# A change to a kernel

A Trainium2 kernel in raw Bass. Each change is traced through the code before it is run; then its result is given, and at the end why.

## The inputs

From the reference program:

~~~python
D_MODEL = 1024
BATCH = 1
SEQ = 1024
DEPTH = 1
DEC_BATCH = 8
DEC_SEQ = 4
PAST_LEN = 512
PAGE_SIZE = 128
NSA_HEADS = 8
NSA_KV_HEADS = 2
NSA_GROUP = NSA_HEADS // NSA_KV_HEADS
NSA_HEAD_DIM = 64
NSA_WIDTH = NSA_HEADS * NSA_HEAD_DIM
NSA_KV_WIDTH = NSA_KV_HEADS * NSA_HEAD_DIM
CMP_BLOCK = 32
CMP_STRIDE = 16
CMP_HIDDEN = 2 * NSA_HEAD_DIM
SEL_BLOCK = 64
SEL_TOPN = 16
WINDOW = 512
GLA_HEADS = 4
GLA_KEY_WIDTH = D_MODEL // 2
GLA_VAL_WIDTH = D_MODEL
GLA_DK = GLA_KEY_WIDTH // GLA_HEADS
GLA_DV = GLA_VAL_WIDTH // GLA_HEADS
GLA_GATE_RANK = 16
GLA_GATE_TAU = 16.0
GLA_CHUNK = 32
Q_BLOCK = 128
NORM_EPS = 1e-6
NEG_INF = -1e30
TINY = 1e-30
FORCE_BONUS = 1e4
IN_SIZES = (NSA_WIDTH, 6 * NSA_KV_WIDTH, 3 * NSA_HEADS, NSA_WIDTH, GLA_KEY_WIDTH, GLA_KEY_WIDTH, GLA_VAL_WIDTH, GLA_GATE_RANK, GLA_VAL_WIDTH, 2 * D_MODEL)
D_IN = NSA_WIDTH * 2 + 6 * NSA_KV_WIDTH + 3 * NSA_HEADS + 2 * GLA_KEY_WIDTH + 2 * GLA_VAL_WIDTH + GLA_GATE_RANK + 2 * D_MODEL
~~~

The reference program's inputs, by name, type and shape:

~~~text
x_prompt: float32 [1, 1024, 1024]
x_sample: float32 [8, 4, 1024]
cache_k_cmp: float32 [1, 40, 128, 2, 64]
cache_v_cmp: float32 [1, 40, 128, 2, 64]
cache_k_slc: float32 [1, 40, 128, 2, 64]
cache_v_slc: float32 [1, 40, 128, 2, 64]
cache_k_win: float32 [1, 8, 512, 2, 64]
cache_v_win: float32 [1, 8, 512, 2, 64]
state_gla: float32 [1, 8, 4, 128, 256]
page_table: int32 [8, 4]
norm_g: float32 [1, 1024]
w_in: float32 [1, 1024, 6952]
phi_k_pe: float32 [1, 32, 64]
phi_k_w1: float32 [1, 2048, 128]
phi_k_w2: float32 [1, 128, 64]
phi_v_pe: float32 [1, 32, 64]
phi_v_w1: float32 [1, 2048, 128]
phi_v_w2: float32 [1, 128, 64]
gla_alpha_up: float32 [1, 16, 512]
gla_alpha_b: float32 [1, 512]
gla_norm_g: float32 [1, 256]
w_branch_a: float32 [1, 512, 1024]
w_branch_b: float32 [1, 1024, 1024]
w_out: float32 [1, 1024, 1024]
final_norm_g: float32 [1024]
~~~

## The kernel

This version passes the check below. Parts that the changes do not touch are left out, as marked.

~~~python
from contextlib import ExitStack
import concourse.bass as bass
from concourse import mybir
F32 = mybir.dt.float32
FR = mybir.dt.float32r
I32 = mybir.dt.int32
ALU = mybir.AluOpType
ACT = mybir.ActivationFunctionType
AX = mybir.AxisListType.X
P = 128
D = 1024
KT = D // P
SEQ = 1024
# ... lines 14 to 16 left out
TILES = PT + 1
# ... lines 18 to 20 left out
H, G, R, HD = 8, 2, 4, 64
CB, CS = 32, 16
NCP = (SEQ - CB) // CS + 1
NCS = (PAST + DS - CB) // CS + 1
WIN = 512
GH, DK, DV = 4, 128, 256
# ... lines 27 to 36 left out
def hybrid_step(nc, a, outs):
# ... lines 38 to 47 left out
    def sem(name):
        if name not in sem_names:
            sem_names[name] = spare.pop() if spare else ctx.enter_context(
                nc.semaphore(name if stage == 0 else f"{name}_{stage}"))
        return sem_names[name]
# ... lines 53 to 59 left out
    def at(name, shape, offset, dt=F32):
        return nc.alloc_sbuf_tensor_at(name, shape, dt, offset=SB0 + offset)
    def linker(eng, name):
        s = sem(name)
        def link(ins):
            link_count[name] = link_count.get(name, 0) + 1
            ins.then_inc(s, 1)
            eng.wait_ge(s, link_count[name])
        return link
    with ctx:
        ps = ctx.enter_context(nc.psum_tensor("ps", [P, 8, 512], F32))
        ident = at("ident", [P, P], 0)
        tri = at("tri", [P, P], 512)
        small = at("small", [P, 256], 1024)
        gate = at("gate", [P, TILES, 24], 2048)
# ... lines 75 to 78 left out
        hH_all = at("hH", [P, 3, KT, NF], HH, FR)
        hL_all = at("hL", [P, 3, KT, NF], HH + 33792, FR)
        hH, hL = (tuple(x[:, n, :, :] for n in range(3)) for x in (hH_all, hL_all))
        RING = HH + 67584
# ... lines 83 to 85 left out
        REST = RING + 28672
# ... lines 87 to 95 left out
        rstd = small[:, 32:41]
# ... lines 97 to 106 left out
        NB = 4
# ... lines 108 to 138 left out
        FIRST = len(tiles)
# ... lines 140 to 145 left out
        tiles += [Tile("mb", f, w_cols(w_in, C_MRG + D + P * f)) for f in range(KT)]
# ... lines 147 to 159 left out
        class Ring:
            def __init__(self, tiles, raw, wH, wL, nraw, whole, of=""):
                self.tiles, self.raw, self.wH, self.wL, self.nraw, self.whole, self.of = tiles, raw, wH, wL, nraw, whole, of
            def load(self, eng, c):
                if c >= self.nraw:
                    eng.wait_ge(sem(f"{self.of}w_low"), c - self.nraw + 1)
                self.start(eng, c)
            def start(self, eng, c):
                t = self.tiles[c]
                view = self.raw[:, c % self.nraw, 0:t.kt * t.m].rearrange("p (k c) -> p k c", c=t.m)
                for rows, col, n, src in t.parts:
                    eng.dma_start(view[rows, :, col:col + n], src).then_inc(sem(f"{self.of}w_loaded{c % self.nraw}"), 16)
            def loaded(self, eng, c):
                eng.wait_ge(sem(f"{self.of}w_loaded{c % self.nraw}"),
                            16 * sum(len(t.parts) for t in self.tiles[c % self.nraw:c + 1:self.nraw]))
            def high(self, act, c):
                self.loaded(act, c)
                if c >= 2:
                    self.tile_done(act, c - 2)
                    act.wait_ge(sem(f"{self.of}w_low"), c - 1)
                n = self.tiles[c].kt * self.tiles[c].m
                nc.scalar.activation(self.wH[:, c % 2, 0:n], self.raw[:, c % self.nraw, 0:n], ACT.Copy)\
                    .then_inc(sem(f"{self.of}w_high"), 1)
            def low(self, dve, c):
                dve.wait_ge(sem(f"{self.of}w_high"), c + 1)
                if c >= 2:
                    self.tile_done(dve, c - 2)
                n = self.tiles[c].kt * self.tiles[c].m
                nc.vector.tensor_tensor(self.wL[:, c % 2, 0:n], self.raw[:, c % self.nraw, 0:n],
                                        self.wH[:, c % 2, 0:n].bitcast(F32), ALU.subtract).then_inc(sem(f"{self.of}w_low"), 1)
            def tile_done(self, eng, c):
                if c < self.whole:
                    eng.wait_ge(sem(f"{self.of}f_done"), c + 1)
                else:
                    eng.wait_ge(sem("u_done"), sum(len(t.thirds) for t in self.tiles[self.whole:c + 1]))
            def products(self, c, n, bank, xH, xL, k0=0, k1=KT):
                t = self.tiles[c]
                for k in range(k0, min(k1, t.kt)):
                    for i, (w, x) in enumerate(((self.wH, xH), (self.wH, xL), (self.wL, xH))):
                        mm = nc.tensor.matmul(ps[0:t.m, bank, 0:NF], w[:, c % 2, t.m * k:t.m * k + t.m],
                                              x[n][:, k, :], start=(k == 0 and i == 0),
                                              stop=(k == t.kt - 1 and i == 2))
                return mm
        ring = Ring(tiles, raw, wH, wL, 2, FIRST)
        qT = at("qT", [P, R, TOK], REST)
        kT = at("kT", [P, 2, TOK], REST + 16896)
        vtok = at("vtok", [P, TILES, 256], REST + 25344)
        kcT = at("kcT", [P, 2, TOK], REST + 34560)
        vT = at("vT", [P, 2, TOK], REST + 43008)
        x_all = at("x_all", [P, TILES, D], REST + 51456)
        ktok = at("ktok", [P, TILES, 512], REST + 51456)
        NSTG = 5
# ... lines 212 to 217 stand in the diff
        vc = at("vc", [P, P], REST + 83648)
        kcs = at("kcs", [P, DB, NCS], REST + 84160)
        vcs = at("vcs", [NCS, DB, P], REST + 85152)
        def fm_tile(j):
            return (kcT[:, 0, :], kcT[:, 1, :], kT[:, 0, :], kT[:, 1, :], vT[:, 0, :], vT[:, 1, :])[j]
        def gather_cmp(pool, n):
            if n >= NPG:
                pool.wait_ge(sem("pT_done"), n - NPG + 1)
            src = a[("cache_k_cmp", "cache_v_cmp")[n // DB]].rearrange("o n (s j) g d -> (o n s) (j g d)", j=4)
            pool.indirect_dma_start(pages[:, n % NPG, :], None, src,
                                    bass.IndirectOffsetOnAxis(ap=idx[:, n % DB:n % DB + 1], axis=0))\
                .then_inc(sem(f"page_loaded{n % NPG}"), 16)
        w1 = at("w1", [P, 16, P], REST + 43008)
        w1L = at("w1L", [P, 16, P], REST + 43008, FR)
        w1H = [at("w1Ha", [P, 8, P], RING + 8192, FR), at("w1Hb", [P, 8, P], REST + 96288, FR)]
        bsumw = at("bsumw", [P, P], REST + 79040)
        ones = small[:, 56:57]
        def load_w1(eng, kv):
            eng.dma_start(w1[:, :, :], a[("phi_k_w1", "phi_v_w1")[kv]][0].rearrange("(s p) c -> p s c", p=P))\
                .then_inc(sem("w1_loaded"), 16)
        def w1_high(act, kv):
            act.wait_ge(sem("w1_loaded"), 16 * (kv + 1))
            for j in range(2):
                nc.scalar.activation(w1H[j][:, :, :], w1[:, 8 * j:8 * j + 8, :], ACT.Copy).then_inc(sem("w1_high"), 1)
        def bias_rows(dve, link, kv):
            dve.wait_ge(sem("w1_loaded"), 16 * (kv + 1))
            if kv == 1:
                dve.wait_ge(sem("hid_done"), 1)
            for s in range(16):
                col = pe2[:, kv, s:s + 1]
                if s == 0:
                    ins = nc.vector.tensor_scalar(bsumw[:, :], w1[:, s, :], col, None, ALU.mult)
                else:
                    ins = nc.vector.scalar_tensor_tensor(out=bsumw[:, :], in0=w1[:, s, :], scalar=col, in1=bsumw[:, :],
                                                         op0=ALU.mult, op1=ALU.add)
                link(ins)
            dve.sem_inc(sem("bias_rows"), 1)
        def w1_low(dve, kv):
            for j in range(2):
                dve.wait_ge(sem("w1_high"), 2 * kv + j + 1)
                nc.vector.tensor_tensor(w1L[:, 8 * j:8 * j + 8, :], w1[:, 8 * j:8 * j + 8, :],
                                        w1H[j][:, :, :].bitcast(F32), ALU.subtract).then_inc(sem("w1_low"), 1)
        NU = 3 * NP
        NE = NU - NLATE
        unit = {"pe": 0, "act": 0, "dve": 0, "sp": 0}
        def unit_of(u):
            c, n = todo[u]
            return c, n, tiles[c], 3 - u % 2 if u < NE else 2
        def gated_before(u):
# ... lines 267 to 270 left out
            else:
                eng.wait_ge(sem("f_act"), u + 1)
        def slot_stored(eng, u):
            if u >= NSTG:
                eng.wait_ge(sem(f"p_stored{u % NSTG}"), 16 * (u // NSTG))
        def units(name, count):
            first = unit[name]
            unit[name] = min(NU, first + count)
            return range(first, unit[name])
        def pe_units(pe, count=1):
            for u in units("pe", count):
                c, n, t, bank = unit_of(u)
                if n == t.thirds[0]:
                    pe.wait_ge(sem("w_low"), c + 1)
                if u >= 2:
                    unit_out(pe, u - 2)
                if u >= NE:
                    unit_out(pe, u - 1)
                ring.products(c, n, bank, hH, hL).then_inc(sem("u_done"), 1)
        def act_units(act, count=1):
            for u in units("act", count):
                c, n, t, bank = unit_of(u)
                act.wait_ge(sem("u_done"), u + 1)
                slot_stored(act, u)
                func = ACT.Sigmoid if t.kind in ("za", "zb", "ma", "mb") else ACT.Copy
                nc.scalar.activation(stg[:, u % NSTG, :], ps[:, bank, 0:NF], func,
                                     scale=DK ** -0.5 if t.kind == "gq" else 1.0).then_inc(sem("f_act"), 1)
                if n == t.thirds[-1] and c + 2 < NT:
                    ring.high(act, c + 2)
        def dve_units(dve, count=1):
            for u in units("dve", count):
                c, n, t, bank = unit_of(u)
                if t.kind in ("za", "zb"):
                    dve.wait_ge(sem("f_act"), u + 1)
                    z, x = stg[:, u % NSTG, :], ps[:, bank, 0:NF]
                    if t.kind == "za":
                        ins = nc.vector.tensor_tensor(z, x, z, ALU.mult)
                    else:
                        ins = nc.vector.scalar_tensor_tensor(out=z, in0=x, scalar=gn_col[:, t.i % 2:t.i % 2 + 1], in1=z,
                                                             op0=ALU.mult, op1=ALU.mult)
                    ins.then_inc(sem("f_dve"), 1)
                if n == t.thirds[-1] and c + 2 < NT:
                    ring.low(dve, c + 2)
        def sp_units(sp, count=1):
            for u in units("sp", count):
                c, n, t, bank = unit_of(u)
                if n == t.thirds[0] and c + 3 < NT:
                    ring.load(sp, c + 3)
                unit_out(sp, u)
# ... lines 320 to 327 stand in the diff
        block = joined.enter_context(nc.Block())
        @block.tensor
        def _(pe):
# ... lines 331 to 341 stand in the diff
                if c >= 1:
                    pe.wait_ge(sem("w_low"), c + 1)
                if c >= 2:
                    pe.wait_ge(sem("t_act"), c - 1)
                for n in range(3):
                    mm = ring.products(c, n, 3 * (c % 2) + n, hH, hL)
                    if n < 2:
                        for t in keys_turned(c)[n:n + 1]:
                            turn_keys(t)
# ... lines 351 to 356 stand in the diff
                pe.wait_ge(sem("h_low"), 3)
                ring.products(0, 0, 0, hH, hL, 0, half)
                turn_x(3)
                turn_x(4)
                ring.products(0, 0, 0, hH, hL, half, KT)
                turn_x(5)
                pe.wait_ge(sem("w_low"), 2)
                ring.products(1, 0, 3, hH, hL, 0, half)
                turn_x(6)
# ... lines 366 to 371 stand in the diff
                pe.wait_ge(sem("h_low"), TILES)
                ring.products(1, 1, 4, hH, hL)
                ring.products(0, 2, 2, hH, hL).then_inc(sem("f_done"), 1)
                ring.products(1, 2, 5, hH, hL).then_inc(sem("f_done"), 1)
            def turn_keys(t):
                n = rows_of(t)
                if t == 0:
                    pe.wait_ge(sem("t_act"), NKEY)
                if t >= 1:
                    pe.wait_ge(sem("ktok_copied"), t)
                    pe.wait_ge(sem("v_copied"), t)
                for j in range(6):
                    mm = nc.tensor.transpose(ps[0:n, 6 + j // 4, P * (j % 4):P * (j % 4) + P],
                                             fm_tile(j)[:, P * t:P * t + n], ident[:, :])
                mm.then_inc(sem("tok_done"), 1)
            def turn_gates():
                for t in range(TILES):
                    n = rows_of(t)
                    mm = nc.tensor.transpose(ps[0:n, 7, 24 * t:24 * t + 24], gaT[0:24, P * t:P * t + n],
                                             ident[0:24, 0:24])
                mm.then_inc(sem("gate_done"), 1)
            pe.wait_ge(sem("consts"), 3)
            first_tiles()
            for c in range(2, FIRST):
                tile(c)
            pe.wait_ge(sem("t_act"), FIRST - 1)
            pe_units(pe)
            pe.wait_ge(sem("t_act"), FIRST)
            turn_gates()
            pe.wait_ge(sem("ga_low"), 1)
            pe_units(pe, 8)
        @block.gpsimd
        def _(pool):
            pool.memset(ssq, 1.0).then_inc(sem("consts"), 1)
            for m in (ident, tri):
                pool.memset(m[:, :], 0.0 if m is ident else 1.0).then_inc(sem("consts0"), 1)
            pool.wait_ge(sem("consts0"), 2)
            pool.affine_select(out=ident[:, :], in_=ident[:, :], compare_op=ALU.not_equal, fill=1.0,
                               base=0, pattern=[[-1, P]], channel_multiplier=1).then_inc(sem("consts"), 1)
            pool.affine_select(out=tri[:, :], in_=tri[:, :], compare_op=ALU.is_ge, fill=0.0,
                               base=0, pattern=[[1, P]], channel_multiplier=-1).then_inc(sem("consts"), 1)
            pool.dma_start(ab_col, a["gla_alpha_b"].rearrange("o (k p) -> p (o k)", p=P),
                           allow_slow_non_contiguous=True).then_inc(sem("vectors"), 16)
            pool.dma_start(gn_col, a["gla_norm_g"].rearrange("o (k p) -> p (o k)", p=P),
                           allow_slow_non_contiguous=True).then_inc(sem("vectors"), 16)
            for v, name in enumerate(("phi_k_pe", "phi_v_pe")):
                for par in range(2):
                    pool.dma_start(pe2[HD * par:HD * par + HD, v, :],
                                   a[name][0].rearrange("(s q) d -> q d s", q=2)[par],
                                   allow_slow_non_contiguous=True).then_inc(sem("vectors"), 16)
            pool.dma_start(pt_all, a["page_table"].rearrange("b g -> (b g)").unsqueeze(0)
                           .to_broadcast([P, DB * NPAGES])).then_inc(sem("table"), 16)
            for r in range(R):
                for g in range(G):
                    pool.memset(slope[:, G * r + g:G * r + g + 1], slope_of(r, g)).then_inc(sem("slopes"), 1)
            pool.wait_ge(sem("slopes"), H)
            for g in range(G):
                for r in range(R):
                    pool.memset(qs_col[HD * g:HD * g + HD, r:r + 1], -HD ** -0.5 / slope_of(r, g))\
                        .then_inc(sem("qscales"), 1)
                pool.wait_ge(sem("qscales"), R * (g + 1))
            for q in range(4):
                pool.iota(pbase[32 * q:32 * q + 32, :], pattern=[[0, 1]], base=0,
                          channel_multiplier=1).then_inc(sem("pbase"), 1)
                pool.wait_ge(sem("pbase"), q + 1)
            pool.memset(gS[64:128, :].bitcast(F32), 0.0).then_inc(sem("gS_zero"), 1)
            pool.wait_ge(sem("gS_zero"), 1)
            pool.wait_ge(sem("idx_ready"), 1)
            for n in range(NPG):
                gather_cmp(pool, n)
        @block.vector
        def _(dve):
            link = linker(dve, "dve_link")
            def variance(i):
                t0, t1 = norm_groups[i]
                dve.wait_ge(sem("squares"), t1)
                link(nc.vector.tensor_scalar(rstd[:, t0:t1], ssq[:, t0:t1], 1.0 / D, EPS, ALU.mult, ALU.add))
                dve.sem_inc(sem("var_ready"), 1)
            def normed(i):
                t0, t1 = norm_groups[i]
# ... lines 452 to 480 stand in the diff
            ring.low(dve, 1)
            low_of_h(3)
            variance(4)
            normed(4)
            low_of_h(4)
            variance(5)
            normed(5)
            low_of_h(5)
            low_of_h(6)
            low_of_h(7)
            low_of_h(8)
            dve.wait_ge(sem("table"), 16)
            dve.wait_ge(sem("pbase"), 4)
            for q in range(NPAGES):
                rr = slice(32 * q, 32 * q + 32)
                link(nc.vector.tensor_scalar(
                    idx[rr, :], pt_all[rr, :].rearrange("p (b g) -> p b g", g=NPAGES)[:, :, q],
                    32, None, ALU.mult))
                link(nc.vector.tensor_tensor(idx[rr, :], idx[rr, :], pbase[rr, :].to_broadcast([32, DB]), ALU.add))
            dve.sem_inc(sem("idx_ready"), 1)
            for c in range(FIRST):
                for t in keys_turned(c):
                    n = rows_of(t)
                    dve.wait_ge(sem("tok_done"), t + 1)
                    nc.vector.tensor_copy(ktok[0:n, t, :], ps[0:n, 6, :]).then_inc(sem("ktok_copied"), 1)
                ring.low(dve, c + 2)
            dve.wait_ge(sem("gS_zero"), 1)
            dve.wait_ge(sem("t_act"), FIRST)
            b = 3 * ((FIRST - 1) % 2)
            nc.vector.tensor_tensor(split3(gS[96:112, :]), ps[64:80, b:b + 3, 0:NF],
                                    split3(gS[64:80, :].bitcast(F32)), ALU.subtract).then_inc(sem("ga_low"), 1)
            dve.wait_ge(sem("vectors"), 16 * 6)
            link(nc.vector.memset(ones, 1.0))
            dve_units(dve, 5)
            bias_rows(dve, link, 0)
            w1_low(dve, 0)
            dve_units(dve, 4)
        @block.scalar
        def _(act):
            def squares(i):
                for t in range(*norm_groups[i]):
                    n = rows_of(t)
                    act.wait_ge(sem(f"x_loaded{t}"), 16)
                    if t >= 1:
                        act.wait_ge(sem("squares"), t)
                    nc.scalar.activation(junk1[0:n, 0:D], x_all[0:n, t, :], ACT.Square,
                                         accum_out=ssq[0:n, t:t + 1]).then_inc(sem("squares"), 1)
            def root(i):
                t0, t1 = norm_groups[i]
                act.wait_ge(sem("var_ready"), i + 1)
# ... lines 531 to 543 stand in the diff
            squares(0)
# ... lines 545 to 555 stand in the diff
            ring.high(act, 1)
            high_of_h(3)
# ... lines 558 to 563 stand in the diff
            high_of_h(6)
            high_of_h(7)
            high_of_h(8)
            act.wait_ge(sem("qscales"), H)
            act.wait_ge(sem("gS_zero"), 1)
            for c in range(FIRST):
                for t in keys_turned(c):
                    n = rows_of(t)
                    act.wait_ge(sem("tok_done"), t + 1)
                    nc.scalar.activation(vtok[0:n, t, :], ps[0:n, 7, 0:256], ACT.Copy).then_inc(sem("v_copied"), 1)
                ring.high(act, c + 2)
                t = tiles[c]
                act.wait_ge(sem("f_done"), c + 1)
                if t.kind == "ga":
                    nc.scalar.activation(split3(gS[64:80, :]), ps[64:80, 3 * (c % 2):3 * (c % 2) + 3, 0:NF], ACT.Copy)\
                        .then_inc(sem("ga_high"), 1)
                    nc.scalar.activation(split3(gaT[:, :]), banks(c % 2, 32), ACT.Copy).then_inc(sem("t_act"), 1)
                    continue
                if t.kind == "q":
                    dst, scale = qT[:, t.i, :], qs_col[:, t.i:t.i + 1]
                else:
                    dst, scale = fm_tile(t.i), 1.0
                nc.scalar.activation(split3(dst), banks(c % 2, t.m), ACT.Copy, scale=scale).then_inc(sem("t_act"), 1)
            act_units(act)
            act.wait_ge(sem("gate_done"), 1)
            nc.scalar.activation(gate[:, 0:PT, :], ps[:, 7, 0:24 * PT].rearrange("p (t c) -> p t c", c=24),
                                 ACT.Sigmoid).then_inc(sem("gate_ready"), 1)
            nc.scalar.activation(gate[0:ST, PT, :], ps[0:ST, 7, 24 * PT:24 * PT + 24], ACT.Sigmoid)\
                .then_inc(sem("gate_ready"), 1)
            act_units(act, 4)
            w1_high(act, 0)
            act_units(act, 4)
        @block.sync
        def _(sp):
            def load_x(t):
                src = a["x_prompt"][0, P * t:P * t + P, :] if t < PT else \
# ... lines 600 to 606 stand in the diff
            load_x(3)
            load_x(4)
            ring.load(sp, 1)
            for t in range(5, TILES):
                load_x(t)
            ring.load(sp, 2)
            def store_tokens():
                for j, (pd, sd) in enumerate(((p_kc, s_kc), (p_vc, s_vc), (p_ks, s_ks), (p_kw, s_kw),
                                              (p_vs, s_vs), (p_vw, s_vw))):
                    src, col = (ktok, P * j) if j < 4 else (vtok, P * (j - 4))
                    win = j in (3, 5)
                    t0 = PT - WIN // P if win else 0
                    name = "ktok_stored" if j < 4 else "stored"
                    store(sp, pd[0, 0].rearrange("(t p) g d -> p t (g d)", p=P), src[:, t0:PT, col:col + P], name)
                    if not win:
                        store(sp, sd[0].rearrange("b s g d -> (b s) (g d)"), src[0:ST, PT, col:col + P], name)
                    else:
                        for b in range(DB):
                            store(sp, sd[0, b, WIN - DS:WIN].rearrange("s g d -> s (g d)"),
                                  src[DS * b:DS * b + DS, PT, col:col + P], name)
            for c in range(FIRST):
                ring.load(sp, c + 3)
                if c == 3:
                    for src, dst in ((a["cache_k_win"], s_kw), (a["cache_v_win"], s_vw)):
                        store(sp, dst[0, :, 0:WIN - DS].rearrange("b s g d -> b (s g d)"),
                              src[0, :, DS:WIN].rearrange("b s g d -> b (s g d)"))
            sp.wait_ge(sem("ktok_copied"), TILES)
            sp.wait_ge(sem("v_copied"), TILES)
            load_w1(sp, 0)
            store_tokens()
            sp.wait_ge(sem("gate_ready"), 2)
            sp_units(sp, 9)
        NX, ROW = 4 + G * NB, 33
        xH = at("xH", [P, NX, 8 * ROW], REST + 51200, FR)
        xr = at("xr0", [P, NX, 8 * ROW], REST + 63872)
        xL = at("xL", [P, NX, 8 * ROW], REST + 63872, FR)
        hid = at("hid", [P, 2, 2 * (64 + DB * NCS)], REST + 76544)
        w2 = at("w2", [P, 2, HD], REST + 100384)
        cbias = at("cbias", [P, 2], REST + 81536)
        NS2, NSH = DB * NCS, NB * NCS
        hid_reads = (8, 12, 20, 24)
        def turn_bank(n, par):
            return (6, 4)[n % 2] + par
        @block.tensor
        def _(pe):
            def turn(st):
                for n in range(NB * st, NB * st + NB):
                    pe.wait_ge(sem(f"page_loaded{n % NPG}"), 16 * (n // NPG + 1))
                    if n >= 2:
# ... lines 656 to 749 left out
        def page_of(copy, eng, par, n, name):
            eng.wait_ge(sem("pT_done"), n + 1)
            for g in range(G):
                ins = copy(xr[HD * par:HD * par + HD, 4 + NB * g + n % NB, :].rearrange(
# ... lines 754 to 756 left out
            ins.then_inc(sem("cX_" + name), 1)
# ... lines 758 to 762 left out
        def _(dve):
            link = linker(dve, "dve_link")
            def batches(st):
                if st >= 1:
                    dve.wait_ge(sem("hid_done"), st)
                for n in range(NB * st, NB * st + NB):
                    page_of(nc.vector.tensor_copy, dve, 0, n, "dve")
                    if n % 2 == 1:
                        dve.wait_ge(sem("cX_high"), n // 2 + 1)
                        nc.vector.tensor_tensor(pair(xL, n // 2), pair(xr, n // 2), pair(xH, n // 2).bitcast(F32),
                                                ALU.subtract).then_inc(sem("cX_low"), 1)
                        dve_units(dve)
            def kX_low(kv):
                dve.wait_ge(sem("kX_high"), kv + 1)
                for i in range(2):
                    ins = nc.vector.tensor_tensor(key_part(xL, i), key_part(xr, i), key_part(xH, i).bitcast(F32), ALU.subtract)
                ins.then_inc(sem("kX_low"), 1)
# ... lines 780 to 822 left out
            for g in range(G):
                rows = slice(HD * g, HD * g + HD)
                for r in range(R):
                    ins = nc.vector.tensor_scalar(kc[rows, r, g, 0:NCP], ps[rows, 1, 0:NCP], slope_of(r, g), None,
                                                  ALU.mult)
                ins.then_inc(sem("c2_copied"), 1)
# ... lines 829 to 852 left out
        def _(act):
            copy = lambda dst, src: nc.scalar.activation(dst, src, ACT.Copy)
# ... lines 855 to 864 left out
            def kX_high(kv):
                act.wait_ge(sem("kX_raw"), 8 * (kv + 1))
                for i in range(2):
                    ins = copy(key_part(xH, i), key_part(xr, i))
                ins.then_inc(sem("kX_high"), 1)
# ... lines 870 to 903 left out
            nc.scalar.activation(gS[0:16, :], gS[64:80, :].bitcast(F32), ACT.Copy).then_inc(sem("gS_ready"), 1)
# ... lines 905 to 917 left out
        oTn = at("oTn", [P, R, SEQ], REST + 34560)
        sP = at("sP", [P, G, NBLK * P], REST + 50944)
        dist = at("dist", [P, SEQ + P], REST + 75520)
        stat = at("stat", [P, 96], REST + 80128)
        Qb = at("Qb", [P, DB, 32], REST + 80512)
        cdist = at("cdist", [P, 2, 512], REST + 96288)
        pPT = at("pPT", [P, NPT, G, 512], REST + 100384)
        aupR = at("aupR", [P, GH * DK], RING + 8192)
        aupS = at("aupS", [P, GH * DK], REST + 81600, FR)
# ... lines 927 to 1001 left out
        og = at("og", [P, TILES, GH * DV], HH)
# ... lines 1003 to 1022 left out
        vh = [at("vh0", [P, TILES, DV], 199776), at("vh1", [P, TILES, DV], 70080)]
        gvT = [at("gvT0", [P, 2, TOK], HH), at("gvT1", [P, 2, TOK], 137024), at("gvT2", [P, 2, TOK], 162880)]
        ogs = at("ogs", [P, 2, 2 * DV], 149184)
        S = at("S", [P, 3, DV], 146112)
# ... lines 1027 to 1051 left out
        xr = at("xr", [P, 3, D], 174816)
        yy = at("yy", [P, 3, D], 187104)
        fg = at("fg", [P, D], 199392)
        jk = at("jk", [P, D], 203488)
        fst = small[:, 136:160]
        mixS = at("mixS", [P, KT, 3 * ST], HH + 33792, FR)
        ysum = at("ysum", [ST, D], 132672)
        ogv = og[:, :, :].rearrange("p t (h v) -> p t h v", h=GH)
        gsv, grv = (x.rearrange("p (t h) -> p t h", h=GH) for x in (gss, grs))
        norm_parts = [lambda x: x[:, 0:PT, 0:GH - 1], lambda x: x[:, 0:PT, GH - 1:GH], lambda x: x[0:ST, PT:TILES, :]]
# ... lines 1062 to 1096 left out
        def wo_high(act, j):
            act.wait_ge(wo_sem(j), 16 if j in (5, 6) else 16 * min(j + 1, 6))
            nc.scalar.activation(woH[j // 4][:, :, P * (j % 4):P * (j % 4) + P],
                                 wo_raw(j).rearrange("p (k c) -> p k c", c=P), ACT.Copy).then_inc(sem("wo_high"), 1)
        def wo_low(dve, j):
            dve.wait_ge(sem("wo_high"), j + 1)
            c = slice(P * (j % 4), P * (j % 4) + P)
            nc.vector.tensor_tensor(woL[j // 4][:, :, c], wo_raw(j).rearrange("p (k c) -> p k c", c=P),
                                    woH[j // 4][:, :, c].bitcast(F32), ALU.subtract).then_inc(sem("wo_low"), 1)
# ... lines 1106 to 1195 left out
        def log_sigmoid(dve, link, h):
            dve.wait_ge(sem("log1p_ready"), h + 1)
            zl = zl_of(h)
            link(nc.vector.scalar_tensor_tensor(out=zl[:, :], in0=zl[:, :], scalar=0.0, in1=ls_of(h),
                                                op0=ALU.min, op1=ALU.subtract))
# ... lines 1201 to 1215 left out
        def spans(dve, link, h):
# ... lines 1217 to 1222 left out
            link(tt(d[:, :, 3:12:8], d[:, :, 7:8].to_broadcast([P, PT, 2]), one[:, :, 0:4:3], ALU.mult))
            link(tt(d[:, :, 10:11], d[:, :, 2:3], d[:, :, 12:13], ALU.mult))
        def scaled(dst, src, h, c0, factors):
            n = factors.shape[2]
            return tt(dst, by_chunk(src)[:, :, c0:c0 + n, :], factors.unsqueeze(3).to_broadcast([P, PT, n, CH]), ALU.mult)
        def later_queries(link, h):
# ... lines 1229 to 1231 left out
            scaled(Q2[i][:, :, :].unsqueeze(2), qd[i], h, 3, d[:, :, 9:10]).then_inc(sem("elem_done"), 1)
        def tail_sums(link, h):
# ... lines 1234 to 1236 left out
            tt(seqs_of(kt[i]), seqs_of(ki[i]), ends.to_broadcast([P, DB, DS]), ALU.mult).then_inc(sem("tails_ready"), 1)
# ... lines 1238 to 1272 left out
        def turned(act, h, p):
# ... lines 1274 to 1277 left out
            if j < 4:
                ins = nc.scalar.activation(vh[h % 2][:, 2 * j:2 * j + 2, :],
                                           ps[:, bank, :].rearrange("p (t c) -> p t c", t=2), ACT.Copy)
            else:
                ins = nc.scalar.activation(vh[h % 2][:, PT, :], ps[:, bank, 0:DV], ACT.Copy)
            ins.then_inc(sem("gv_copied"), 1)
        def tail_keys(act, h, j):
            act.wait_ge(sem("w4_done"), 2 * h + j + 1)
            nc.scalar.activation(kt[h % 2][:, 512 * j:512 * j + 512], ps[:, 2 + j, :], ACT.Copy)\
# ... lines 1287 to 1571 left out
        def _(pool):
            link = linker(pool, "pool_link")
            for i in range(PT):
# ... lines 1575 to 1583 left out
                link(nc.gpsimd.tensor_tensor(v, v, slope[:, :].unsqueeze(2).to_broadcast([P, H, 64]), ALU.mult))
# ... lines 1585 to 1635 left out
            link(nc.gpsimd.tensor_copy(tris[:, :], tri[0:ST, 0:ST]))
# ... lines 1637 to 1653 left out
        def _(dve):
# ... lines 1655 to 1657 left out
            wide = lambda ap: ap.unsqueeze(2).to_broadcast([P, H, 64])
            def cmp_score(i):
# ... lines 1660 to 1670 left out
                nc.vector.tensor_tensor(v8(cD[:, i % 2, :]), v8(t), wide(m), ALU.subtract)\
# ... lines 1672 to 1699 left out
            def score(m):
                for p in range(parts_to[m - 1] if m else 0, parts_to[m]):
# ... lines 1702 to 1713 left out
                    b0 = SEQ if br == 1 and nk == 5 and c == 0 else SEQ - P * (nk - c)
                    for g in range(G):
                        low = mcol[:, 2 * (n % 8) + g:2 * (n % 8) + g + 1]
                        if c > 0:
                            dve.wait_ge(sem("scored"), 2 * p + g - 1)
                        nc.vector.tensor_tensor_reduce(
                            sP[:, g, P * (spot[n] + c):P * (spot[n] + c + w)], ps[:, 4 * upper(m) + g, P * f:P * (f + w)],
                            dist[:, b0:b0 + P * w], slope_of(r, g), 3e38 if c == 0 else low, ALU.add, ALU.min, low)\
# ... lines 1722 to 1755 left out
            def z_score(u):
                gp, br = ZU[u]
                low = zmin[u % 2]
# ... lines 1759 to 1761 left out
                if br == 2:
                    nc.vector.tensor_tensor_reduce(zSc[:, gp, :], ps[:, 3, 0:NCS], zcb, 1.0, 3e38, ALU.add, ALU.min, low)\
# ... lines 1764 to 1766 left out
                link(nc.vector.tensor_tensor_reduce(zS[:, 0:PAST], ps[:, 3, :], zb[:, br, 0:PAST], 1.0, 3e38, ALU.add,
                                                    ALU.min, low))
                nc.vector.tensor_tensor_reduce(zS[:, PAST:NK], zN[:, 2 * gp + br, :], znew[:, gp, :], 1.0, low, ALU.add,
                                               ALU.min, low).then_inc(sem("z_scored"), 1)
# ... lines 1771 to 1874 left out
            for a in range(1, M0, 2):
# ... lines 1876 to 1885 left out
                if a == 9:
# ... lines 1887 to 1889 left out
                    nc.vector.tensor_tensor(aupS[0:64, :], aupR[0:64, :], aupS[0:64, :].bitcast(F32), ALU.subtract)
# ... lines 1891 to 1897 left out
        def _(act):
            copy = lambda dst, src: nc.scalar.activation(dst, src, ACT.Copy)
# ... lines 1900 to 2060 left out
        def _(pe):
# ... lines 2062 to 2159 left out
            def turn(p):
# ... lines 2161 to 2166 left out
                for t in range(4 * j, min(4 * j + 4, TILES)):
# ... lines 2168 to 2221 left out
            for n, t in enumerate(order):
# ... lines 2223 to 2232 left out
                if n == TILES - 1:
# ... lines 2234 to 2236 left out
        def _(pool):
# ... lines 2238 to 2241 left out
            def o_rest(r):
                pool.wait_ge(sem("o_high"), r + 1)
                nc.gpsimd.tensor_tensor(oL[:, r, :], oF[:, r, :], oH[:, r, :].bitcast(F32), ALU.subtract)\
                    .then_inc(sem("o_low"), 1)
            def normed(h):
                pool.wait_ge(sem("g_rstd"), 1 if h + 1 < GH else 2)
                nc.gpsimd.tensor_tensor(ogv[:, 0:PT, h, :], ogv[:, 0:PT, h, :],
                                        grv[:, 0:PT, h].unsqueeze(2).to_broadcast([P, PT, DV]), ALU.mult)\
# ... lines 2250 to 2264 left out
        def _(dve):
            link = linker(dve, "dve_link")
            def masked(h, j):
# ... lines 2268 to 2270 left out
                tt(AT[:, 512 * j:512 * j + 512].rearrange("p (t i) -> p t i", t=4),
                   ps[:, j, :].rearrange("p (t i) -> p t i", t=4),
                   tri[:, :].unsqueeze(1).to_broadcast([P, 4, P]), ALU.mult).then_inc(sem("at_copied"), 1)
            def state(h, t):
# ... lines 2275 to 2279 left out
                if t >= 1:
# ... lines 2281 to 2284 left out
                    ins = nc.vector.scalar_tensor_tensor(out=dst, in0=S[:, t % 3, :], scalar=decs[h % 2][:, t, 10:11],
                                                         in1=u, op0=ALU.mult, op1=ALU.add)
                else:
                    ins = nc.vector.tensor_copy(dst, u)
                ins.then_inc(sem("S_ready"), 1)
            def sample(h):
                dve.wait_ge(sem("sA_done"), h + 1)
                link(tt(Km[:, :, :], ps[:, 3, 0:P].unsqueeze(1).to_broadcast([P, 2, P]),
                        bmt[:, :].unsqueeze(2).to_broadcast([P, 2, P]), ALU.mult))
# ... lines 2294 to 2338 left out
            for h in range(1, GH):
# ... lines 2340 to 2373 left out
                if not next1:
                    mring.low(dve, 0)
                    dve.wait_ge(sem("o_high"), R)
                    tt(oL[:, R - 1, :], oF[:, R - 1, :], oH[:, R - 1, :].bitcast(F32), ALU.subtract)\
                        .then_inc(sem("o_low_last"), 1)
                    mring.low(dve, 1)
# ... lines 2380 to 2392 left out
            def low_of_og(f):
                dve.wait_ge(sem("og_high"), f + 1)
                nc.vector.tensor_tensor(ogL[:, f, :], z_of("zb", f)[:, :], ogH[:, f, :].bitcast(F32),
                                        ALU.subtract).then_inc(sem("og_low"), 1)
            dve.wait_ge(sem("g_squares"), variance_after[0])
            variance(1)
            for c in range(KT):
# ... lines 2400 to 2415 left out
                mring.low(dve, c + 2)
            for f in range(KT):
# ... lines 2418 to 2424 left out
                if f + 2 < KT:
                    mring.low(dve, c + 2)
# ... lines 2427 to 2429 left out
                nc.vector.tensor_tensor(mixL[f][:, :], x, mixH[:, f, :].bitcast(F32), ALU.subtract)\
# ... lines 2431 to 2434 left out
            def y_add(n):
# ... lines 2436 to 2445 left out
                if n < TILES - 1:
# ... lines 2447 to 2453 left out
                nc.vector.tensor_scalar(fst[:, 20:21], fst[:, 19:20], 1.0 / D, EPS, ALU.mult, ALU.add)\
                    .then_inc(sem("half_var"), 1)
                dve.wait_ge(sem("y_done"), n + 1)
                nc.vector.tensor_tensor(y[:, 512:D], ps[:, b + 1, :], x[:, 512:D], ALU.add).then_inc(sem("y_added"), 1)
            def y_finish(n):
                m = rows_of(order[n])
                ss, r = fst[0:m, 2 * n:2 * n + 1], fst[0:m, 2 * n + 1:2 * n + 2]
                if n < TILES - 1:
                    dve.wait_ge(sem("y_squared"), n + 1)
                    nc.vector.tensor_scalar(r, ss, 1.0 / D, EPS, ALU.mult, ALU.add).then_inc(sem("y_var"), 1)
                else:
                    dve.wait_ge(sem("y_squared"), n + 2)
                    dve.wait_ge(sem("half_var"), 1)
                    nc.vector.scalar_tensor_tensor(out=r, in0=ss, scalar=1.0 / D, in1=fst[:, 20:21], op0=ALU.mult,
# ... lines 2468 to 2470 left out
                w = D if n < TILES - 1 else 512
                for c in range(0, D, w):
# ... lines 2473 to 2475 left out
            for n in range(TILES):
# ... lines 2477 to 2479 left out
        def _(act):
# ... lines 2481 to 2489 left out
            def output(h, t):
                act.wait_ge(sem("go_done"), ncore * h + t + 1)
                nc.scalar.activation(og[:, t, DV * h:DV * h + DV], ps[:, 6 + t % 2, 0:DV], ACT.Copy)\
# ... lines 2493 to 2500 left out
            def o_high(r):
                act.wait_ge(sem("o_gated"), r + 1)
                act.wait_ge(sem("oS_gated"), r + 1)
                nc.scalar.activation(oH[:, r, :], oF[:, r, :], ACT.Copy).then_inc(sem("o_high"), 1)
            def sample_output(h):
# ... lines 2506 to 2508 left out
                nc.scalar.activation(ogs[:, h % 2, :], ps[:, 6, :], ACT.Copy).then_inc(sem("go_copied"), 1)
# ... lines 2510 to 2512 left out
            for h in range(GH):
# ... lines 2514 to 2526 left out
                for t in range(PT):
# ... lines 2528 to 2536 left out
                    if not next1 and t >= 2:
                        if t < 6:
                            o_high(t - 2)
                        elif t == 7:
                            mring.high(act, 0)
                            mring.high(act, 1)
# ... lines 2543 to 2554 left out
            for h in range(GH):
                nc.scalar.activation(ogv[0:ST, PT, h, :], ogv[0:ST, PT, h, :], ACT.Copy,
                                     scale=grv[0:ST, PT, h:h + 1]).then_inc(sem("sample_normed"), 1)
            for c in range(KT):
                for f in turns[c]:
                    act.wait_ge(sem("og_cut"), 3 * f + 3)
                    nc.scalar.activation(ogH[:, f, :], z_of("zb", f)[:, :], ACT.Copy).then_inc(sem("og_high"), 1)
                mring.high(act, c + 2)
            for f in range(KT):
                if f + 2 < KT:
                    mring.high(act, KT + f + 2)
# ... lines 2566 to 2573 left out
                nc.scalar.activation(mixH[:, f, :], z_of("mb", f)[:, :], ACT.Copy).then_inc(sem("mix_high"), 1)
            act.wait_ge(sem("mix_high"), KT)
            act.wait_ge(sem("ogT_done"), 3 * KT)
            nc.scalar.activation(mixS[:, :, ST:2 * ST], mixH[:, :, SEQ:TOK].bitcast(F32), ACT.Copy)\
# ... lines 2578 to 2589 left out
            for n, t in enumerate(order):
                if t == PT:
# ... lines 2592 to 2594 left out
                    nc.scalar.activation(ysum[:, :], ps[ST:2 * ST, b:b + 2, :].rearrange("p a c -> p (a c)"), ACT.Copy)\
# ... lines 2596 to 2598 left out
                if n < TILES - 1:
                    y_square(yy[0:m, n % 3, :], ss, n + 1)
                else:
                    y_square(yy[:, n % 3, 0:512], fst[:, 19:20], n + 1)
                    y_square(yy[:, n % 3, 512:D], ss, n + 2)
# ... lines 2604 to 2606 left out
        def _(sp):
# ... lines 2608 to 2691 left out
            sp.dma_start(fg[:, :], a["final_norm_g"].unsqueeze(0).to_broadcast([P, D])).then_inc(sem("fg_loaded"), 16)
            for n, t in enumerate(order):
                if n + 3 < TILES:
# ... lines 2695 to 2698 left out
                w = D if n < TILES - 1 else 512
                for c in range(0, D, w):
# ... lines 2701 to 2709 left out
_INS = ["x_prompt", "x_sample", "cache_k_cmp", "cache_v_cmp", "cache_k_slc", "cache_v_slc", "cache_k_win",
        "cache_v_win", "state_gla", "page_table", "norm_g", "w_in", "phi_k_pe", "phi_k_w1", "phi_k_w2",
        "phi_v_pe", "phi_v_w1", "phi_v_w2", "gla_alpha_up", "gla_alpha_b", "gla_norm_g", "w_branch_a",
        "w_branch_b", "w_out", "final_norm_g"]
_OUTS = ([(1, SEQ, D), (DB, DS, D)] + [(1, 1, SEQ, G, HD)] * 4 + [(1, 1, WIN, G, HD)] * 2 + [(1, 1, GH, DK, DV)]
# ... lines 2715 to 2730 left out
~~~

## The check

Each version is built for the chip and then run in the instruction-level simulator with its race detector on. The run must end, and the outputs must be finite and agree with the reference within bounds. A version can fail by a data race, a semaphore race, a deadlock, NaN or inf, wrong values, a read of memory that it has not written, or a refusal by the build. The simulator fills memory that was never written with NaN and refuses most reads of bytes that still belong to an earlier tile.

## Change 1, to the kernel above

~~~diff
--- before.py
+++ after.py
@@ -212,6 +212,7 @@
         stg = at("stg", [P, NSTG, NF], REST + 89248)
         ngb = at("ngb", [P, D], REST + 88320)
         junk1 = at("junk1", [P, D], REST + 92416)
+        grow1 = at("grow1", [1, D], REST + 101152)
         NPG = 4
         pages = at("pages", [P, NPG, 512], REST + 101152)
         kc = at("kc", [P, R, G, 64], REST + 81600)
@@ -320,8 +321,13 @@
                 sp.dma_start(spill_of(t.kind, t.i)[:, NF * n:NF * n + NF], stg[:, u % NSTG, :])\
                     .then_inc(sem(f"p_stored{u % NSTG}"), 16)
         norm_groups = ((0, 1), (1, 2), (2, 3), (3, 5), (5, 7), (7, TILES))
-        def x_bank(t):
-            return 6 - 2 * (t % 2)
+        def x_banks(t):
+            return (6, 7) if t == 0 else (4, 5) if t == 1 else (0, 3) if t == 2 else (4, 5) if t % 2 == 0 else (6, 7)
+        def xT_of(t):
+            b0, b1 = x_banks(t)
+            return ps[:, b0:b1 + 1:b1 - b0, :].rearrange("p b (k c) -> p b k c", c=P)
+        def by_bank(h):
+            return h.rearrange("p (b k) c -> p b k c", b=2)
         def keys_turned(c):
             return range(TILES)[2 * (c - NKEY):2 * (c - NKEY) + 2] if c >= NKEY else range(0)
         joined = ExitStack()
@@ -331,11 +337,10 @@
             def turn_x(t):
                 n = rows_of(t)
                 pe.wait_ge(sem("xn_ready"), t + 1)
-                if t >= 2:
-                    pe.wait_ge(sem("h_low"), t - 1)
-                b = x_bank(t)
+                if t >= 3:
+                    pe.wait_ge(sem("h_low"), t - 2 if t < 5 else t - 1)
                 for k in range(KT):
-                    mm = nc.tensor.transpose(ps[:, b + k // 4, P * (k % 4):P * (k % 4) + n],
+                    mm = nc.tensor.transpose(ps[:, x_banks(t)[k // 4], P * (k % 4):P * (k % 4) + n],
                                              x_all[0:n, t, P * k:P * k + P], ident[0:n, 0:n])
                 mm.then_inc(sem("xT_done"), 1)
             def tile(c):
@@ -351,6 +356,11 @@
                 mm.then_inc(sem("f_done"), 1)
             def first_tiles():
                 half = KT // 2
+                pe.wait_ge(sem("ng_loaded"), 16)
+                for j in range(2):
+                    mm = nc.tensor.matmul(ps[:, 1 + j, :], tri[0:1, :], grow1[:, 512 * j:512 * j + 512],
+                                          start=True, stop=True)
+                mm.then_inc(sem("ng_spread"), 1)
                 for t in range(3):
                     turn_x(t)
                 pe.wait_ge(sem("w_low"), 1)
@@ -366,6 +376,7 @@
                 ring.products(1, 0, 3, hH, hL, half, KT)
                 turn_x(7)
                 pe.wait_ge(sem("h_low"), 6)
+                pe.wait_ge(sem("ng_copied"), 1)
                 ring.products(0, 1, 1, hH, hL, 0, half)
                 turn_x(8)
                 ring.products(0, 1, 1, hH, hL, half, KT)
@@ -452,29 +463,30 @@
                 dve.wait_ge(sem("sd_ready"), i + 1)
                 link(nc.vector.reciprocal(rstd[:, t0:t1], ssq[:, t0:t1]))
                 if i == 0:
-                    dve.wait_ge(sem("ng_loaded"), 16)
+                    dve.wait_ge(sem("ng_spread"), 1)
+                if i == 5:
+                    dve.wait_ge(sem("ng_copied"), 1)
+                g_rows = ps[:, 1:3, :].rearrange("p b c -> p (b c)") if i < 5 else ngb
                 for t in range(t0, t1):
                     n = rows_of(t)
                     nc.vector.scalar_tensor_tensor(out=x_all[0:n, t, :], in0=x_all[0:n, t, :],
-                                                   scalar=rstd[0:n, t:t + 1], in1=ngb[0:n, :],
+                                                   scalar=rstd[0:n, t:t + 1], in1=g_rows[0:n, :],
                                                    op0=ALU.mult, op1=ALU.mult).then_inc(sem("xn_ready"), 1)
             def low_of_h(t):
-                b = x_bank(t)
                 dve.wait_ge(sem("h_high"), t + 1)
                 for x, c, w, off in pieces(t):
-                    ins = nc.vector.tensor_tensor(hL[x][:, :, c:c + w],
-                                                  ps[:, b:b + 2, :].rearrange("p b (k c) -> p (b k) c", c=P)[:, :, off:off + w],
-                                                  hH[x][:, :, c:c + w].bitcast(F32), ALU.subtract)
+                    ins = nc.vector.tensor_tensor(by_bank(hL[x][:, :, c:c + w]), xT_of(t)[:, :, :, off:off + w],
+                                                  by_bank(hH[x][:, :, c:c + w].bitcast(F32)), ALU.subtract)
                 ins.then_inc(sem("h_low"), 1)
             variance(0)
             normed(0)
             variance(1)
             normed(1)
-            low_of_h(0)
             variance(2)
             normed(2)
+            low_of_h(0)
+            ring.low(dve, 0)
             low_of_h(1)
-            ring.low(dve, 0)
             low_of_h(2)
             variance(3)
             normed(3)
@@ -531,13 +543,11 @@
                 act.wait_ge(sem("squares"), t1)
                 nc.scalar.activation(ssq[:, t0:t1], rstd[:, t0:t1], ACT.Sqrt).then_inc(sem("sd_ready"), 1)
             def high_of_h(t):
-                b = x_bank(t)
                 act.wait_ge(sem("xT_done"), t + 1)
                 for x, c, w, off in pieces(t):
-                    ins = nc.scalar.activation(hH[x][:, :, c:c + w],
-                                               ps[:, b:b + 2, :].rearrange("p b (k c) -> p (b k) c", c=P)[:, :, off:off + w],
-                                               ACT.Copy)
+                    ins = nc.scalar.activation(by_bank(hH[x][:, :, c:c + w]), xT_of(t)[:, :, :, off:off + w], ACT.Copy)
                 ins.then_inc(sem("h_high"), 1)
+            act.dma_start(grow1[:, :], a["norm_g"]).then_inc(sem("ng_loaded"), 16)
             act.wait_ge(sem("consts"), 1)
             nc.scalar.activation(rstd[:, TILES - 1:TILES], ssq[:, 0:1], ACT.Sqrt).then_inc(sem("table_ready"), 1)
             act.wait_ge(sem("table_ready"), 1)
@@ -545,11 +555,11 @@
             root(0)
             squares(1)
             root(1)
-            high_of_h(0)
             squares(2)
             root(2)
+            high_of_h(0)
+            ring.high(act, 0)
             high_of_h(1)
-            ring.high(act, 0)
             high_of_h(2)
             squares(3)
             root(3)
@@ -558,6 +568,9 @@
             squares(4)
             root(4)
             high_of_h(4)
+            act.wait_ge(sem("ng_spread"), 1)
+            nc.scalar.activation(ngb[:, :], ps[:, 1:3, :].rearrange("p b c -> p (b c)"), ACT.Copy)\
+                .then_inc(sem("ng_copied"), 1)
             squares(5)
             root(5)
             high_of_h(5)
@@ -600,7 +613,6 @@
                     a["x_sample"].rearrange("b s d -> (b s) d")
                 sp.dma_start(x_all[0:rows_of(t), t, :], src).then_inc(sem(f"x_loaded{t}"), 16)
             load_x(0)
-            sp.dma_start(ngb[:, :], a["norm_g"][0].unsqueeze(0).to_broadcast([P, D])).then_inc(sem("ng_loaded"), 16)
             load_x(1)
             load_x(2)
             ring.load(sp, 0)
~~~

### Trace

1. The diff, hunk by hunk.
- Hunk 1: new tensor `grow1` [1, D] fp32 at REST + 101152, the offset of `pages`.
- Hunk 2: `x_bank` becomes `x_banks(t)`: t=0 (6,7), t=1 (4,5), t=2 (0,3), later even t (4,5), odd t (6,7). New views `xT_of`, `by_bank`.
- Hunk 3: `turn_x` waits `h_low` from t >= 3, with value t-2 for t < 5, else t-1.
- Hunk 4: PE waits `ng_loaded`, runs two K=1 matmuls of `tri[0:1, :]` and `grow1` into banks 1, 2, increments `ng_spread`.
- Hunk 5: PE waits `ng_copied` before `ring.products(0, 1, 1, ...)` into bank 1.
- Hunk 6: `normed(i)` reads the gain from `ps[:, 1:3, :]` for i < 5, from `ngb` for i = 5; DVE order changed.
- Hunk 7: `high_of_h` uses `xT_of`; ACT issues the DMA into `grow1`.
- Hunk 8: ACT order changed.
- Hunk 9: ACT copies `ps[:, 1:3, :]` to `ngb` after `high_of_h(4)`, increments `ng_copied`.
- Hunk 10: the SP broadcast load of `ngb` is removed.

2. Does `grow1` collide with `pages`? It takes 4096 bytes, REST + 101152 to 105247, inside the 8192 bytes of `pages`. It also starts past `junk1`, which ends at 92416 + 4096 = 96512. Pool's gathers follow `pool.wait_ge(sem("idx_ready"), 1)`. DVE raises `idx_ready` long after `dve.wait_ge(sem("ng_spread"), 1)`, the completion of the last read of `grow1`. That chain orders the reuse.

3. Are the spread values right and legal? `pe.wait_ge(sem("consts"), 3)` precedes `first_tiles()`, so both `affine_select`s are complete. With `pattern=[[1, P]], channel_multiplier=-1` and `is_ge`, partition 0 keeps 1.0 in every column. Each output is [128, 512] fp32, one bank, `start=True`, K=1 from partition 0. Only j=1 carries the increment; the Trainium skill, TensorE: Matmul & The Clock Gate, states that matmuls finish in program order, so j=0 is covered. `ng_loaded` has one DMA and one wait at 16.

4. Bank reuse in `turn_x`, TILES = 9 (groups end at `(7, TILES)`, loops reach 8).
- t=0, 1, 2: first use of (6,7), (4,5), (0,3).
- t=3: (6,7), previous user t=0, waits `h_low` >= 1.
- t=4: (4,5), previous t=1, waits 2.
- t=5: (6,7), previous t=3, waits 4.
- t=6: (4,5), previous t=4, waits 5.
- t=8: (4,5), previous t=6, waits 7.
`h_low` = t+1 follows `low_of_h(t)`, which waited `h_high` >= t+1, so both readers are done. `ring.products(0, 0, 0, ...)` into bank 0 follows `pe.wait_ge(sem("h_low"), 3)`, which covers t=2; the products into bank 3 come later still. Every count matches.

5. Shapes. For t=2, `ps[:, 0:4:3, :]` selects banks 0 and 3, giving [P, 2, 4, 128] after the rearrange. `by_bank` turns [P, 8, w] into [P, 2, 4, w], with k = 4b + k', matching `x_banks(t)[k // 4]`. `scalar_tensor_tensor` has one PSUM tensor input, `in1`, and the `rstd` scalar is in SBUF: legal for VectorE.

6. Can the new orders deadlock? ACT: squares/root 0..2, `high_of_h(0)`, `ring.high(act, 0)`, `high_of_h(1)`, `high_of_h(2)`. DVE: variance/normed 0..2, `low_of_h(0)`, `ring.low(dve, 0)`, `low_of_h(1)`, `low_of_h(2)`. PE turns 0..2 need only `xn_ready` 1..3, which need `ng_spread` and `sd_ready`. The copy of hunk 9 needs `xT_done` >= 5, i.e. `turn_x(4)`, issued far ahead of PE's `ng_copied` wait. `normed(5)` waits on the same copy, and `turn_x(7)` needs `normed(5)`; the copy depends on neither. No cycle forms.

7. Is the overwrite of banks 1 and 2 by the products ordered after all readers? PE waits `h_low` >= 6 and `ng_copied` >= 1. `turn_x(7)` earlier waited `xn_ready` >= 8, so all `normed(0..4)` reads (t = 0..6) are complete. Bank 2 is written later by `ring.products(0, 2, 2, ...)`. Both are closed. `ngb` is now written only by the ACT copy, and its printed reader `normed(5)` waits `ng_copied`; other uses in left-out lines cannot be judged.

8. Do ScalarE and VectorE read banks 1 and 2 at once? The ACT copy reads `ps[:, 1:3, :]` on all 128 partitions. DVE reads the same banks in `normed(4)`, for t = 5 and 6, since `i < 5`.
- Before the copy, ACT has passed `root(4)` (raising `sd_ready` to 5), then `high_of_h(4)` with `xT_done` >= 5, then `ng_spread` >= 1.
- `xT_done` >= 5 means `turn_x(4)` finished, which waited `xn_ready` >= 5: the reads of t = 0..4 are complete. Reads of t = 5, 6 are not covered.
- `root(4)` waited `var_ready` >= 5, raised in `variance(4)`, which DVE issues before `normed(4)`. That says nothing about `normed(4)`.
- DVE's `normed(4)` waits on ACT only through `sd_ready` >= 5. The `ng_copied` wait stands under `if i == 5` alone.
- The next DVE wait on ACT, `h_high` >= 5 in `low_of_h(4)`, comes after `normed(4)` and refers to the instruction before the copy.
So no semaphore path links the copy with the two `scalar_tensor_tensor` instructions of `normed(4)`, in either direction.

9. Does the overlap also occur in time? `root(4)` releases DVE, which runs a short reciprocal and then two 1024-column reads of banks 1, 2. ACT meanwhile runs `high_of_h(4)`, whose `xT_done` wait depends on `turn_x(4)` and may already be met, and then the copy. The two windows lie next to each other. The Trainium skill, PSUM — Partial Sum Buffer, states that two different engines on one bank and quadrant at once raise `PSUM_COLLISION`, read against read included, and that colliding readers mostly get wrong data. This is a PSUM bank conflict with nothing ordering it.

10. Remaining places. `high_of_h(t)` and `low_of_h(t)` on one bank pair stay ordered by `h_high`. For t=2, ACT reads banks 0 and 3 while DVE may read banks 1 and 2 in later `normed` calls: distinct banks. `high_of_h(4)` reads (4,5) and has no conflict with the copy's banks. The removed SP load carried no wait. Semaphore use grows by two names; `sem` allocation details are partly left out.

11. Weighing. Build legality, values, bank reuse by PE and liveness all close on quoted lines. One fault remains: the unordered ScalarE read and VectorE read of banks 1 and 2, step 8. The missing order holds on every schedule, though the physical collision depends on timing, and whether the detector counts a read against a read as a bank conflict is the open point. The forecast is a data race in the form of a PSUM bank conflict between the `ngb` copy and `normed(4)`.

Verdict before the run: it fails with a data race (chance of passing: 30 in 100).

### Result

The version failed with a data race.

~~~text
PsumBankConflict: PSUM bank conflict (core 0): DVE READ(ps) and the earlier Activation READ(ps) both use PSUM bank 1, partitions 0-31, and nothing orders them: the earlier instruction is Activation instruction #23 and engine DVE is only synchronized with Activation instructions through #21.
Prior Instruction I-1620 : ACT Activation wait:S[ng_spread]>=1 out=[dt.float32@ngb_69_set:[[1024, 128], [1, 1024]]] in=[dt.float32@ps_set+512:[[4096, 128], [1, 1024]], 0, 1, 0] func=ActivationFunctionType.Copy  update:S[ng_copied]++1
Current Instruction I-1417 : DVE TensorScalarPtr wait:S[dve_link]>=10 out=[dt.float32@x_all_66_set+5120:[[9216, 128], [1, 1024]]] in=[dt.float32@x_all_66_set+5120:[[9216, 128], [1, 1024]], dt.float32@small_51_set+37:[[256, 128], [1, 1]], dt.float32@ps_set+512:[[4096, 128], [1, 1024]]] op0=AluOpType.mult reverse0=False op1=AluOpType.mult reverse1=False apply_transpose=False is_tensor_scalar_addr=False is_scalar_tensor_tensor=True is_tensor_tensor_scan=False negate_second_output=False  update:S[xn_ready]++1
~~~

## Trying a fix

Step 8 found this fault. Current I-1417 is the t = 5 read in `normed(4)` (`+5120`, `small+37`, bank 1). Prior I-1620, Activation #23, is the `ngb` copy; DVE knows Activation only through #21, likely `root(4)`. The copy needs `xn_ready` >= 7.

~~~diff
--- before.py
+++ after.py
@@ -570,4 +570,5 @@
             high_of_h(4)
             act.wait_ge(sem("ng_spread"), 1)
+            act.wait_ge(sem("xn_ready"), 7)
             nc.scalar.activation(ngb[:, :], ps[:, 1:3, :].rearrange("p b c -> p (b c)"), ACT.Copy)\
                 .then_inc(sem("ng_copied"), 1)
~~~

Groups 0 to 4 raise `xn_ready` once for each of t = 0 to 6, so 7 covers every DVE read of banks 1 and 2. `normed(4)` needs only `root(4)` and earlier ACT work, so the wait closes no cycle. The increments to 8 and 9 follow `ng_copied`, hence the wait. No tensor or semaphore is added. The remaining risk is a hidden fault in the strided banks 0 and 3 or in left-out lines. Chance of passing: 88 in 100.

The patched version passed the check.

The run confirms that `xn_ready` >= 7 orders the copy after both multiplies of `normed(4)`; it was a simulator run, with no run on a chip. The patch cures the fault and keeps the whole change. It gives up the overlap of the copy, and of `squares(5)` behind it, with `normed(4)`. The forecast's "every DVE read of banks 1 and 2" is too wide: 7 covers the gain reads before the copy.

## Why change 1 failed

The deciding rule comes from the Trainium skill, PSUM — Partial Sum Buffer: two engines must not use one bank and quadrant at once, even when both read. On a chip an overlap raises `PSUM_COLLISION` and gives mostly wrong read data; whether it overlaps in time is not run. Before the change a DMA filled `ngb` in SBUF, so neither engine read the gain from PSUM, and the gain reads needed only the wait for `ng_loaded` before them.

The trace in hindsight. The forecast was right. Step 8 decided it, and step 9 supplied the read-against-read rule. The result settles step 11's open point: the detector counts a ScalarE read against a VectorE read as a bank conflict. Step 4 inferred `TILES` = 9 from the loops; the stride 9216 = 9 × 1024 in the message confirms it. Steps 7 and 10 noted left-out lines on `ngb` and `sem`; the patched version keeps `ngb` and passed, so nothing there failed the check. The run showed no second fault behind the first. Step 10 has a false detail, which changes nothing in the verdict: while ACT reads banks 0 and 3 for t = 2, DVE cannot be reading banks 1 and 2 in `normed`. `high_of_h(2)` waits for `xT_done` >= 3, so `normed(2)` is complete, and `normed(3)` stands behind `low_of_h(2)`, which waits for `h_high` >= 3.

To carry over. When a change adds an access to a PSUM bank that another engine also reads or writes, list every access to that bank by loop index and find an ordering path for each pair on different engines that shares a quadrant, read against read included. A wait guarded by one index covers only that trip and later ones.
